# A change to a kernel

A Trainium2 kernel in raw Bass. Each change is traced through the code before it is run; then its result is given, and at the end why.

## The inputs

From the reference program:

~~~python
D_MODEL = 1024
BATCH = 1
SEQ = 2048
DEPTH = 1
DEC_BATCH = 1
DEC_SEQ = 32
PAST_LEN = 512
CHUNK = 64
Q_BLOCK = 128
ROPE_THETA = 500000.0
EPS = 1e-6
N_HEADS_A = 8
NOPE_DIM = 64
ROPE_DIM = 32
V_DIM_A = 64
Q_LORA = 384
KV_LORA = 256
N_HEADS_B = 8
N_KV_B = 2
HEAD_DIM_B = 64
ROT_DIM_B = HEAD_DIM_B // 4
N_IDX_HEADS = 8
IDX_DIM = 64
ROT_DIM_IDX = IDX_DIM // 4
TOPK_MAX = 256
D_FF = 2816
MIX_WIDTH = N_HEADS_A * V_DIM_A + N_HEADS_B * HEAD_DIM_B
IN_SIZES = (Q_LORA, KV_LORA, ROPE_DIM,
            N_HEADS_B * HEAD_DIM_B, N_KV_B * HEAD_DIM_B, N_KV_B * HEAD_DIM_B,
            N_IDX_HEADS * IDX_DIM, IDX_DIM, N_IDX_HEADS)
IN_COLS = sum(IN_SIZES)
kernel_name = "hybrid_mla_dsa_streaming_step"
_drawn_inputs = setup_inputs
def setup_inputs(seed: int = 0) -> dict:
    key = jax.random.key(seed)
    ks = jax.random.split(key, 20)
    nrm = lambda k, shape, s=1.0: jax.random.normal(k, shape, jnp.float32) * s
    gain = lambda k, n: 1.0 + 0.02 * jax.random.normal(k, (DEPTH, n), jnp.float32)
    return {
        "x_prompt": nrm(ks[0], (BATCH, SEQ, D_MODEL)),
        "x_sample": nrm(ks[1], (DEC_BATCH, DEC_SEQ, D_MODEL)),
        "cache_mla_latent": nrm(ks[2], (DEPTH, DEC_BATCH, PAST_LEN, KV_LORA)),
        "cache_mla_krope": nrm(ks[3], (DEPTH, DEC_BATCH, PAST_LEN, ROPE_DIM)),
        "cache_dsa_k": nrm(ks[4], (DEPTH, DEC_BATCH, PAST_LEN, N_KV_B, HEAD_DIM_B)),
        "cache_dsa_v": nrm(ks[5], (DEPTH, DEC_BATCH, PAST_LEN, N_KV_B, HEAD_DIM_B)),
        "cache_idx_k": nrm(ks[6], (DEPTH, DEC_BATCH, PAST_LEN, IDX_DIM)),
        "attn_norm": gain(ks[7], D_MODEL),
        "w_in": nrm(ks[8], (DEPTH, D_MODEL, IN_COLS), D_MODEL ** -0.5),
        "q_a_norm": gain(ks[9], Q_LORA),
        "w_q_b": nrm(ks[10], (DEPTH, Q_LORA, N_HEADS_A * (NOPE_DIM + ROPE_DIM)), Q_LORA ** -0.5),
        "kv_a_norm": gain(ks[11], KV_LORA),
        "w_kv_b": nrm(ks[12], (DEPTH, KV_LORA, N_HEADS_A * (NOPE_DIM + V_DIM_A)), KV_LORA ** -0.5),
        "w_o": nrm(ks[13], (DEPTH, MIX_WIDTH, D_MODEL), MIX_WIDTH ** -0.5),
        "ffn_norm": gain(ks[14], D_MODEL),
        "w_gate": nrm(ks[15], (DEPTH, D_MODEL, D_FF), D_MODEL ** -0.5),
        "w_up": nrm(ks[16], (DEPTH, D_MODEL, D_FF), D_MODEL ** -0.5),
        "w_down": nrm(ks[17], (DEPTH, D_FF, D_MODEL), D_FF ** -0.5),
        "final_norm": 1.0 + 0.02 * jax.random.normal(ks[18], (D_MODEL,), jnp.float32),
    }
def setup_inputs(seed=0):
    import zlib
    import numpy as np
    out = dict(_drawn_inputs(seed))
    spreads = {}
    factors = {'attn_norm': 2.837,
     'q_a_norm': 8.0,
     'kv_a_norm': 2.818,
     'ffn_norm': 3.908,
     'final_norm': 2.895}
    for name, (base, spread) in spreads.items():
        noise = np.random.default_rng([zlib.crc32(name.encode()), seed]).standard_normal(out[name].shape)
        drawn = base * np.exp(spread * noise) if base else spread * noise
        out[name] = __import__('jax').numpy.asarray(drawn.astype(out[name].dtype))
    for name, factor in factors.items():
        out[name] = (out[name] * factor).astype(out[name].dtype)
    return out
~~~

## The kernel

This version passes the check below. Parts that the changes do not touch are left out, as marked.

~~~python
from contextlib import ExitStack
import numpy as np
import concourse.bass as bass
from concourse import mybir
F32 = mybir.dt.float32
F32R = mybir.dt.float32r
U32 = mybir.dt.uint32
U16 = mybir.dt.uint16
BF16 = mybir.dt.bfloat16
ALU = mybir.AluOpType
ACT = mybir.ActivationFunctionType
AX = mybir.AxisListType
ts, ds = bass.ts, bass.ds
P = 128
D, SEQ, NEW, PAST = 1024, 2048, 32, 512
KD = D // P
CHUNK, THETA, EPS = 64, 500000.0, 1e-6
HA, NOPE, ROPE, VA = 8, 64, 32, 64
QL, KVL = 384, 256
HB, NKV, DH = 8, 2, 64
HI, DI = 8, 64
# ... lines 22 to 24 left out
QK = NOPE + ROPE
C_Q, C_KV, C_KR = 0, QL, QL + KVL
C_QB = C_KR + ROPE
C_KB = C_QB + HB * DH
C_VB = C_KB + NKV * DH
C_IQ = C_VB + NKV * DH
C_IK = C_IQ + HI * DI
C_IW = C_IK + DI
NCOL = C_IW + HI
R_KR = KVL
R_KB = R_KR + ROPE
R_IK = R_KB + NKV * DH
TP = SEQ // P
T = TP + 1
TPAST = PAST // P
TK = TP + TPAST + 1
LAST = TP
LASTK = TK - 1
NTOK = T * P
# ... lines 44 to 50 left out
        self.eng, self.sem, self.per = eng, sem, per
# ... lines 52 to 55 left out
        ins.then_inc(self.sem, 1)
    def done(self, ins):
        self.up(ins)
        self.eng.wait_ge(self.sem, self.base + self.n)
def split_products(pe, out, lhs, rhs, start, stop):
# ... lines 61 to 66 stand in the diff
        ctx.callback(self.clear)
    def sb(self, name, shape, dt=F32):
        return self.ctx.enter_context(self.nc.sbuf_tensor(f"{self.tag}_{name}", shape, dt))
    def ps(self, name, shape=(P, 512), dt=F32):
        return self.ctx.enter_context(self.nc.psum_tensor(f"{self.tag}_{name}", list(shape), dt))
    def sem(self, name):
        self.sems.append(self.nc.alloc_semaphore(f"{self.tag}_{name}"))
        return self.sems[-1]
# ... lines 75 to 78 left out
def project(nc, io, scr):
    with ExitStack() as ctx:
        m = Mem(nc, ctx, "pj")
        w_hi, w_lo = m.sb("w_hi", [P, KD, NCOL], F32R), m.sb("w_lo", [P, KD, NCOL], F32R)
        wqb = m.sb("wqb", [P, 3, HA * QK])
        g_attn, g_q, g_kv = m.sb("g_attn", [P, KD]), m.sb("g_q", [P, QL]), m.sb("g_kv", [P, KVL])
        rope16, rope32 = m.sb("rope16", [P, T, 2, ROT // 2]), m.sb("rope32", [P, T, 2, ROPE // 2])
        ident = m.sb("ident", [P, P])
        x, xt = m.sb("x", [P, D]), m.sb("xt", [P, KD, P])
        xt_hi, xt_lo = m.sb("xt_hi", [P, KD, P], F32R), m.sb("xt_lo", [P, KD, P], F32R)
        z, zr = m.sb("z", [P, NCOL]), m.sb("zr", [P, NCOL])
        stage = [z, zr, m.sb("stage2", [P, NCOL]), m.sb("stage3", [P, NCOL])]
        S = len(stage)
        squares = m.sb("squares", [P, D], BF16)
        squares_z = m.sb("squares_z", [P, QL], BF16)
        stat = m.sb("stat", [P, 16])
        tmp = m.sb("tmp", [P, 4, 10, ROT // 2])
        tmq = m.sb("tmq", [P, 4, HA, ROPE // 2])
        qlt = m.sb("qlt", [P, 3, P])
# ... lines 98 to 104 stand in the diff
        s_wg, s_whi, s_wlo = m.sem("w_gained"), m.sem("w_hi_done"), m.sem("w_lo_done")
        s_x, s_xt = m.sem("x_in"), m.sem("xt_in")
        s_hi, s_lo, s_sq = m.sem("xt_hi_done"), m.sem("xt_lo_done"), m.sem("x_squared")
        s_inv, s_rstd = m.sem("x_mean_inverted"), m.sem("x_rstd")
        s_zmm, s_zev = m.sem("z_products"), m.sem("z_taken")
        s_zsq, s_zinv, s_zrs = m.sem("z_squared"), m.sem("z_mean_inverted"), m.sem("z_rstd")
# ... lines 111 to 123 stand in the diff
            def load_w(k):
                if k >= S:
                    sp.wait_ge(s_wlo, k - S + 1)
                sp.dma_start(stage[k % S][:, :], io["w_in"][k * P:(k + 1) * P, :]).then_inc(s_w[k % S], 16)
# ... lines 128 to 133 left out
            for src, dst in ((io["g_q"], g_q[:, :]), (io["g_kv"], g_kv[:, :]),
                             (io["rope16"], rope16[:, :, :, :]), (io["rope32"], rope32[:, :, :, :]),
                             (io["ident"], ident[:, :]),
                             (io["w_q_b"].rearrange("(k p) n -> p k n", p=P), wqb[:, :, :])):
                sp.dma_start(dst, src).then_inc(s_const, 16)
            def load(i):
                sp.wait_ge(s_sq, i)
                sp.wait_ge(s_hi, i)
                sp.wait_ge(s_lo, i)
# ... lines 143 to 152 stand in the diff
                    r, k = slice(0, NEW), slice(LASTK * P, TK * P)
                    o, dst, n = "s_", r, NEW
                else:
                    o, dst, k, n = "p_", ts(i, P), ts(i, P), P
                for name, c, w in (("latent", C_KV, KVL), ("krope", C_KR, ROPE), ("k", C_KB, NKV * DH),
                                   ("v", C_VB, NKV * DH), ("ik", C_IK, DI)):
                    sp.dma_start(io[o + name][dst, :], zr[0:n, c:c + w]).then_inc(s_zst, 16)
                sp.dma_start(scr["krow"][k, 0:R_KB], zr[:, C_KV:C_KV + R_KB]).then_inc(s_zst, 16)
                sp.dma_start(scr["kbv"][k, :], zr[:, C_KB:C_IQ]).then_inc(s_zst, 16)
                sp.dma_start(scr["ik"][k, :], zr[:, C_IK:C_IW]).then_inc(s_zst, 16)
                sp.dma_start(scr["iw"][i, :, :], zr[:, C_IW:NCOL]).then_inc(s_zst, 16)
            load(1)
            store_z(0)
            with sp.Fori(1, LAST) as i:
                load(i + 1)
                store_q(i - 1)
                store_z(i)
            store_q(LAST - 1)
# ... lines 171 to 186 stand in the diff
                    act.wait_ge(s_zmm, 4 * i)
                act.activation(xt_hi[:, :, :], xt[:, :, :], ACT.Copy).then_inc(s_hi, 1)
            def power(i):
                act.wait_ge(s_x, 16 * i + 16)
# ... lines 191 to 196 left out
            def take_z(i, steady=False):
# ... lines 198 to 202 left out
                for c, (a, b) in enumerate(CH):
                    if c == len(CH) - 1 and not (isinstance(i, int) and i == 0):
                        take_fill(i - 1, B_QL)
# ... lines 206 to 213 left out
                if steady:
                    take_fill(i - 1, B_QA0)
                act.wait_ge(s_zinv, i + 1)
                act.activation(stat[:, 8:10], stat[:, 6:8], ACT.Sqrt).then_inc(s_zrs, 1)
            def take_fill(i, b):
                act.wait_ge(s_tr, (i + 1) * NB + b + 1)
                src = pb[BANK[b]]
                if b == B_QL:
                    out, src = qlt[:, :, :], src[:, 0:QL]
                elif b in (B_QA0, B_QA1):
# ... lines 224 to 233 stand in the diff
            def post(i, b0):
                for b in range(b0, NB):
                    take_fill(i, b)
            cut(0)
            power(0)
            for k in range(KD):
                act.wait_ge(s_wg, k + 1)
                act.activation(w_hi[:, k, :], stage[k % S][:, :], ACT.Copy).then_inc(s_whi, 1)
# ... lines 242 to 247 left out
            with act.Fori(1, LAST) as i:
                take_z(i, steady=True)
                cut(i + 1)
                post(i - 1, B_QA1)
                rstd(i + 1)
            take_z(LAST)
            post(LAST - 1, B_QA0)
            take_fill(LAST, B_QL)
            post(LAST, B_QA0)
        @block.tensor
        def _(pe):
            def z_products(i):
                pe.wait_ge(s_hi, i + 1)
                pe.wait_ge(s_lo, i + 1)
                for c, (a, b) in enumerate(CH):
# ... lines 263 to 266 left out
                    for k in range(KD):
                        mm = split_products(pe, zp[c][:, 0:b - a], (xt_hi[:, k, :], xt_lo[:, k, :]),
                                            (w_hi[:, k, a:b], w_lo[:, k, a:b]), k == 0, k == KD - 1)
                    mm.then_inc(s_zmm, 1)
            def free(i, b, frm):
# ... lines 272 to 278 stand in the diff
            def post(i):
                pe.wait_ge(s_ev, (i + 1) * NB + B_QL + 1)
                for n, b in enumerate((B_QA0, B_QA1)):
                    free(i, b, B_T0 + n)
                    for k in range(3):
# ... lines 284 to 293 stand in the diff
                    for h in range(4):
                        mm = pe.transpose(pb[BANK[b]][0:QK, h * P:(h + 1) * P], qar[:, 4 * n + h, :], ident[:, :])
                    mm.then_inc(s_tr, 1)
            def first_products():
                pe.wait_ge(s_hi, 1)
                pe.wait_ge(s_lo, 1)
                for k in range(KD):
                    pe.wait_ge(s_whi, k + 1)
                    pe.wait_ge(s_wlo, k + 1)
                    for c, (a, b) in enumerate(CH):
# ... lines 304 to 307 left out
            pe.sem_inc(s_tr, NB)
            first_products()
            pe.wait_ge(s_const, 16 * N_CONST)
            with pe.Fori(1, T) as i:
# ... lines 312 to 316 left out
        def _(dve):
            dve.sem_inc(s_qr, 1)
# ... lines 319 to 347 left out
            def z_rows(i):
                if not (isinstance(i, int) and i == 0):
                    dve.wait_ge(s_tr, i * NB + B_T0)
                    dve.wait_ge(s_zst, i * ZST)
# ... lines 352 to 358 left out
                for c, n, w, tab in ((C_KR, 1, ROPE, rope32), (C_QB, 10, DH, rope16), (C_IQ, 9, DH, rope16)):
                    r = tab.shape[-1]
                    src, dst = heads(z, c, n, w), heads(zr, c, n, w)
# ... lines 362 to 366 left out
            def rotate_qa(i):
                dve.wait_ge(s_ev, (i + 1) * NB + B_QA1 + 1)
                dve.wait_ge(s_tr, (i + 1) * NB)
# ... lines 370 to 378 left out
            def gain(k):
                dve.wait_ge(s_w[k % S], 16 * (k // S + 1))
                dve.tensor_scalar(stage[k % S][:, :], stage[k % S][:, :], g_attn[:, k:k + 1], None, ALU.mult).then_inc(s_wg, 1)
            gain(0)
            for k in range(KD):
# ... lines 384 to 387 left out
                dve.tensor_tensor(w_lo[:, k, :], stage[k % S][:, :], w_hi[:, k, :].bitcast(F32), ALU.subtract).then_inc(s_wlo, 1)
# ... lines 389 to 409 left out
def keys_and_sample(nc, io, scr, kv):
# ... lines 411 to 413 left out
    G = 2
    old, new = slice(0, PAST), slice(LASTK * P, LASTK * P + NEW)
    with ExitStack() as ctx:
        m = Mem(nc, ctx, "kt")
        wkv = m.sb("wkv", [P, 2, 2, HA, NOPE])
        ident = m.sb("ident", [P, P])
        rows, kbv = ([m.sb(f"{x}{a}", [P, w]) for a in range(2)] for x, w in (("rows", R_KB), ("kbv", 3 * P)))
# ... lines 421 to 427 left out
        qi, qa, qb = m.sb("qi", [DI, HI, NEW]), m.sb("qa", [QK, HA, NEW]), m.sb("qb", [P, HB // G, NEW])
# ... lines 429 to 437 left out
        out_a, out_b, blank = m.sb("out_a", [NEW, HA * VA]), m.sb("out_b", [P, G, DH]), m.sb("blank", [P, D // 4])
# ... lines 439 to 445 left out
        in_const, in_index, in_qi, in_iw, in_lat, in_qa = (m.sem(x) for x in ("fold_in", "index_keys_in", "qi_in", "iw_in", "lat_in", "qa_in"))
        in_wk, in_kb, in_qb, in_vb = (m.sem(x) for x in ("w_k_in", "cached_kb_in", "qb_in", "cached_vb_in"))
        s_turn, s_take = m.sem("turned"), m.sem("turned_taken")
# ... lines 449 to 451 left out
        s_vec, s_blank, s_store = m.sem("vector_steps"), m.sem("blank_ready"), m.sem("out_stored")
        s_const, s_vb = m.sem("const_in"), m.sem("vb_in")
        s_rows, s_kbv, s_ik = ([m.sem(f"{x}{a}_in") for a in range(2)] for x in ("rows", "kbv", "ik"))
# ... lines 455 to 461 left out
        def _(sp):
            sp.dma_start(ident[:, :], io["ident"]).then_inc(s_const, 16)
            for k in range(2):
                for a in range(2):
                    src = io["w_kv_b"][k * P:(k + 1) * P, :].rearrange("p (h a d) -> p a h d", a=2, d=NOPE)[:, a, :, :]
                    sp.dma_start(wkv[:, k, a, :, :], src).then_inc(s_const, 16)
            for j in range(TP):
# ... lines 469 to 471 left out
                sp.dma_start(rows[j % 2][:, :], scr["krow"][ts(j, P), :]).then_inc(s_rows[j % 2], 16)
                for half in range(2):
                    sp.dma_start(kbv[j % 2][:, 0:2 * P].rearrange("p (g c d) -> p g c d", g=NKV, c=2)[:, :, half, :],
                                 scr["kbv"][ts(j, P), 0:P].rearrange("p (g d) -> p g d", g=NKV)).then_inc(s_kbv[j % 2], 16)
                    sp.dma_start(kbv[j % 2][:, 2 * P + half * DI:2 * P + (half + 1) * DI], scr["ik"][ts(j, P), :]).then_inc(s_ik[j % 2], 16)
                sp.dma_start(kv["VB"][:, j, :], scr["kbv"][ts(j, P), P:2 * P]).then_inc(s_vb, 16)
            sp.wait_ge(s_blank, 1)
            for a in range(0, D, D // 4):
                sp.dma_start(scr["o"][LAST * P + NEW:(LAST + 1) * P, a:a + D // 4], blank[NEW:P, :]).then_inc(s_store, 16)
            sp.wait_ge(s_oat, 1)
            sp.dma_start(scr["o"][LAST * P:LAST * P + NEW, 0:HA * VA], out_a[:, :]).then_inc(s_store, 16)
            for g in range(G):
# ... lines 484 to 490 stand in the diff
        def _(pool):
            last = len(BL) - 1
            pool.dma_start(ik_kr[:, 0:last, 0:DI], blocks(io["c_ik"][old, :])).then_inc(in_index, 16)
            pool.dma_start(ik_kr[0:NEW, last, 0:DI], scr["ik"][new, :]).then_inc(in_index, 16)
# ... lines 495 to 502 stand in the diff
            pool.dma_start(lat[0:NEW, last, :], scr["krow"][new, 0:KVL]).then_inc(in_lat, 16)
            pool.dma_start(fold[:, :], io["fold32"]).then_inc(in_const, 16)
            pool.dma_start(qa[:, :, :], scr["qT"][LAST, 2, 0:QK, :, :, :].rearrange("d e h t -> d (e h) t")[:, :, 0:NEW]).then_inc(in_qa, 16)
            pool.dma_start(w_k[:, :, :], io["w_kT"]).then_inc(in_wk, 16)
# ... lines 507 to 513 stand in the diff
        @block.tensor
        def _(pe):
            def turn(src, rows_, to):
                for j, (a, w) in enumerate(BL):
                    mm = pe.transpose(to[0:rows_, a:a + w], src(j)[0:w], ident[0:w, 0:w])
                mm.then_inc(s_turn, 1)
            def turn_probs(x, to):
                for j, (a, w) in enumerate(BL):
                    mm = pe.transpose(to[0:w, j * P:(j + 1) * P], prob[x][:, a:a + w], ident[:, :])
                mm.then_inc(s_turn, 1)
            def index_product(g):
                for a, w in HALVES:
                    mm = pe.matmul(p_s[:, a:a + w], qi[:, 4 * g:4 * g + 4, :], ikr_t[0:DI, a:a + w], start=True, stop=True)
                mm.then_inc(s_index, 1)
            def add_heads():
                for a, w in HALVES:
                    for g in range(G):
                        mm = pe.matmul(p_s[:, a:a + w], fold[:, :], rel[g][:, a:a + w], start=g == 0, stop=g == G - 1)
                mm.then_inc(s_fold, 1)
            def query_latents():
                for c in range(2):
                    for h in range(HA):
                        at = (c * HA + h) * NEW
# ... lines 537 to 548 left out
            def a_values():
                for g in range(G):
                    for h in range(4):
                        at = (4 * g + h) * VA
# ... lines 553 to 555 left out
            def sample_piece(j):
# ... lines 557 to 559 left out
                if j == 1:
                    pe.wait_ge(in_qi, 32)
# ... lines 562 to 600 left out
                if j == 10:
                    for g in range(G):
                        pe.wait_ge(s_mixed, g + 1)
                        for c in range(2):
                            mm = pe.transpose(p_x[:, g * 512 + c * P:g * 512 + (c + 1) * P], mixed[:, g, c * P:(c + 1) * P], ident[:, :])
                        mm.then_inc(s_turn, 1)
                if j == 11:
# ... lines 608 to 614 stand in the diff
                            mm = pe.matmul(p_b[g][:, a:a + w], qb[g * DH:(g + 1) * DH, :, :], kb_t[g * DH:(g + 1) * DH, a:a + w], start=True, stop=True)
                        mm.then_inc(s_sb, 1)
            def sample_end():
                for g in range(G):
                    pe.wait_ge(s_exp, G + g + 1)
                    turn_probs(G + g, p_b[g])
                pe.wait_ge(in_vb, 32)
                for g in range(G):
                    pe.wait_ge(s_take, 12 + 2 * g)
                    for j, (a, w) in enumerate(BL):
                        mm = pe.matmul(p_b[g][:, 0:DH], probt[g][0:w, j, :], vb[0:w, j, g * DH:(g + 1) * DH], start=j == 0, stop=j == len(BL) - 1)
                    mm.then_inc(s_ob, 1)
            pe.sem_inc(s_tr, 2)
            pe.wait_ge(s_const, 16 * 5)
            for j in range(TP):
                pe.wait_ge(s_rows[j % 2], 16 * (j // 2 + 1))
                pe.wait_ge(s_ka, 2 * j + 1)
                for k in range(2):
                    mm = pe.transpose(p_lat[:, k * P:(k + 1) * P], rows[j % 2][:, k * P:(k + 1) * P], ident[:, :])
# ... lines 634 to 657 left out
        def _(act):
            def take(n, to, src):
                act.wait_ge(s_turn, n)
                act.activation(to, src, ACT.Copy).then_inc(s_take, 1)
            def take_probs(n, g, src):
                act.wait_ge(s_turn, n)
                w = BL[-1][1]
                act.activation(probt[g][:, 0:4, :], src[:, 0:4 * P], ACT.Copy).then_inc(s_take, 1)
                act.activation(probt[g][0:w, 4, :], src[0:w, 4 * P:5 * P], ACT.Copy).then_inc(s_take, 1)
# ... lines 667 to 669 left out
            def sample_piece(j):
# ... lines 671 to 692 left out
                if j == 11:
                    act.wait_ge(s_oa, 1)
                    act.activation(out_a[:, :], p_s[0:NEW, 0:HA * VA], ACT.Copy).then_inc(s_oat, 1)
# ... lines 696 to 700 left out
            act.sem_inc(s_lat, 1)
            act.sem_inc(s_kb, 2)
            act.sem_inc(s_v, 1)
            for j in range(TP):
# ... lines 705 to 708 left out
                act.activation(kv["KB"][0:DH, :, ts(j, P)], p_kb[0:DH, 0:3 * P].rearrange("p (a t) -> p a t", a=3), ACT.Copy).then_inc(s_kb, 1)
                act.wait_ge(s_kbl, j + 1)
                act.activation(kb_hi[DH:P, :], p_kb[DH:P, 0:3 * P], ACT.Copy).then_inc(s_kb, 1)
                act.wait_ge(s_kv, 2 * (j + 2))
                act.activation(kv["VA"][:, j, :], p_v[:, :], ACT.Copy).then_inc(s_v, 1)
# ... lines 714 to 716 left out
        def _(dve):
# ... lines 718 to 722 left out
            def minimum(x, src, mask, scale):
                dve.tensor_tensor_reduce(prob[x][:, :], src[:, 0:W], mask, scale, 3e38, ALU.add, ALU.min, negm[:, x:x + 1]).then_inc(s_min, 1)
# ... lines 725 to 738 left out
            def sample_piece(j):
# ... lines 740 to 764 left out
                if j == 9:
                    for g in range(G):
                        dve.wait_ge(s_exp, g + 1)
                        step(dve.reciprocal(rinv[:, g:g + 1], rsum[:, g:g + 1]))
                        dve.wait_ge(s_mix, G)
# ... lines 770 to 775 left out
            def sample_end():
# ... lines 777 to 787 left out
                for g in range(G):
                    dve.wait_ge(s_exp, G + g + 1)
                    step(dve.reciprocal(rinv[:, G + g:G + g + 1], rsum[:, G + g:G + g + 1]))
                for g in range(G):
                    dve.wait_ge(s_ob, g + 1)
                    dve.tensor_scalar(out_b[:, g, :], p_b[g][:, 0:DH], rinv[:, G + g:G + g + 1], None, ALU.mult).then_inc(s_obt, 1)
            dve.sem_inc(s_kbl, 1)
            dve.sem_inc(s_keys, 2)
            dve.sem_inc(s_ka, 2)
            dve.sem_inc(s_kv, 2)
            dve.sem_inc(s_kt, 2)
            for j in range(TP):
                dve.wait_ge(s_rows[j % 2], 16 * (j // 2 + 1))
                dve.wait_ge(s_kt, 2 * (j + 1))
                dve.tensor_copy(keys[:, :, NOPE:QK], rows[j % 2][:, None, R_KR:R_KB].broadcast_to([P, HA, ROPE])).then_inc(s_keys, 1)
                dve.wait_ge(s_kb, 2 * (j + 2))
                dve.tensor_tensor(kv["KB"][DH:P, :, ts(j, P)], p_kb[DH:P, 0:3 * P].rearrange("p (a t) -> p a t", a=3),
                                  kb_hi[DH:P, :].bitcast(F32).rearrange("p (a t) -> p a t", a=3), ALU.subtract).then_inc(s_kbl, 1)
                dve.wait_ge(s_kv, 2 * (j + 1) + 1)
                dve.tensor_copy(keys[:, :, 0:NOPE], p_k[:, :].rearrange("p (h d) -> p h d", h=HA)).then_inc(s_keys, 1)
                for a in range(2):
                    dve.wait_ge(s_kt, 2 * (j + 1) + a + 1)
                    dve.tensor_copy(kv["KA"][:, 4 * a:4 * a + 4, ts(j, P)], p_t[a][0:QK, :].rearrange("p (h t) -> p h t", h=4)).then_inc(s_ka, 1)
                sample_piece(j)
            sample_end()
def mix_out(nc, io, scr, head):
    with ExitStack() as ctx:
        m = Mem(nc, ctx, "mx")
        w_hi, w_lo = m.sb("w_hi", [P, KD, D], F32R), m.sb("w_lo", [P, KD, D], F32R)
        stage = [m.sb(f"stage{k}", [P, D]) for k in range(KD)]
        g_ffn, ident = m.sb("g_ffn", [P, D]), m.sb("ident", [P, P])
# ... lines 819 to 863 left out
        def _(pe):
# ... lines 865 to 875 left out
            def products(i):
                pe.wait_ge(s_ohi, 2 * (i + 2))
                pe.wait_ge(s_olo, 2 * (i + 2))
                for n in range(2):
                    pe.wait_ge(s_x1, 2 * (i + 1))
                    for k in range(KD):
                        at, to = slice(k * P, (k + 1) * P), slice(n * 512, (n + 1) * 512)
# ... lines 883 to 893 left out
            def first_products():
# ... lines 895 to 897 left out
                for k in range(KD):
                    pe.wait_ge(s_whi, k + 1)
                    pe.wait_ge(s_wlo, k + 1)
                    for n in range(2):
                        at, to = slice(k * P, (k + 1) * P), slice(n * 512, (n + 1) * 512)
# ... lines 903 to 962 left out
        def _(dve):
# ... lines 964 to 970 left out
            def split_o(i):
                for n in range(2):
                    to = slice(n * 512, (n + 1) * 512)
                    dve.wait_ge(s_ohi, 2 * (i + 1) + n + 1)
                    dve.tensor_tensor(ot_lo[:, to], p_o[n][:, :], ot_hi[:, to].bitcast(F32), ALU.subtract).then_inc(s_olo, 1)
            def residual(i):
# ... lines 977 to 980 left out
                for n in range(2):
                    to = slice(n * 512, (n + 1) * 512)
# ... lines 983 to 992 left out
            def split_h(i):
                for n in range(2):
                    to = slice(n * 512, (n + 1) * 512)
# ... lines 996 to 1014 left out
def ffn(nc, io, scr, head):
# ... lines 1016 to 1018 left out
    with ExitStack() as ctx:
        m = Mem(nc, ctx, "ff")
        h_hi, h_lo, stage = head.h_hi, head.h_lo, head.stage
# ... lines 1022 to 1027 left out
        bank = [m.ps(f"bank{a}") for a in range(8)]
# ... lines 1029 to 1053 left out
        def _(sp):
# ... lines 1055 to 1058 left out
            def free(u):
                sp.wait_ge(s_whi, u - 1)
                sp.wait_ge(s_wlo, u - 1)
            sp.dma_start(g_final[:, :], io["g_final"]).then_inc(s_const, 16)
            for gr in groups:
# ... lines 1064 to 1071 left out
                for j in range(2 * DOWN):
# ... lines 1073 to 1075 left out
                    src = io["w_down"][f * P:(f + k) * P, n * 512:(n + 1) * 512].rearrange("(f p) d -> p f d", p=P)
# ... lines 1077 to 1080 left out
        def _(pool):
# ... lines 1082 to 1085 left out
            for gr in groups:
# ... lines 1087 to 1098 left out
                for i, t in enumerate(gr.tiles):
                    pool.wait_ge(s_out, gr.y0 + i + 1)
                    rows, y = (slice(0, NEW), io["y_sample"]) if t == LAST else (slice(t * P, (t + 1) * P), io["y_prompt"])
# ... lines 1102 to 1104 left out
        def _(pe):
            def gate_up(gr, a, q):
                pe.wait_ge(s_wlo, gr.unit0 + a + 2 * q + 1)
                for x in range(gr.halves):
                    n = gr.block0 + gr.halves * (2 * q + a) + x
                    b = a if gr.halves == 1 else x
                    to = slice(x * gr.Nh, (x + 1) * gr.Nh)
                    pe.wait_ge(s_prod, n + 1)
                    for c in range(2):
                        for k in range(KD):
                            at = slice(c * D + k * P, c * D + (k + 1) * P)
# ... lines 1116 to 1118 left out
            def down(gr, n):
                nt = len(gr.tiles)
                for j, (f0, fs) in enumerate(SWEEP):
# ... lines 1122 to 1126 left out
                    for x in range(fs):
                        f = f0 + x
                        for i in range(nt):
# ... lines 1130 to 1133 left out
                            at, tok = slice(x * 512, (x + 1) * 512), slice(i * P, i * P + gr.rows(i))
# ... lines 1135 to 1154 left out
        def _(act):
# ... lines 1156 to 1160 left out
            def gate_block(gr, a, q, u, more):
                for x in range(gr.halves):
                    n = gr.block0 + gr.halves * (2 * q + a) + x
                    b = a if gr.halves == 1 else x
                    to = slice(x * gr.Nh, (x + 1) * gr.Nh)
# ... lines 1166 to 1202 left out
        def _(dve):
# ... lines 1204 to 1207 left out
            def block_product(gr, a, q):
                for x in range(gr.halves):
                    n = gr.block0 + gr.halves * (2 * q + a) + x
                    b = a if gr.halves == 1 else x
                    to = slice(x * gr.Nh, (x + 1) * gr.Nh)
# ... lines 1213 to 1217 left out
            for gr in groups:
# ... lines 1219 to 1223 left out
                for n in range(2):
                    for i in range(nt):
                        r = gr.rows(i)
                        to = x1[0:r, i, n * 512:(n + 1) * 512]
# ... lines 1228 to 1237 left out
class FfnHead:
# ... lines 1239 to 1241 left out
        self.stage = [m.sb(f"stage{a}", [P, 2 * D]) for a in range(2)]
# ... lines 1243 to 1246 left out
    def load_h(self, eng, scr, i, t, n, sem):
        for a, dst in enumerate((self.h_hi, self.h_lo)):
            src = scr["h2T"][t, :, a, :].rearrange("p (k t) -> p k t", k=KD)
            eng.dma_start(dst[:, :, i * P:i * P + n].bitcast(F32), src[:, :, 0:n]).then_inc(sem, 16)
    def load_gate_up(self, eng, io, a, q, sem):
        for n, w in enumerate(("w_gate", "w_up")):
            src = io[w].rearrange("(k p) f -> p k f", p=P)[:, :, ds(q * 2 * P + a * P, P)]
            dst = self.stage[a][:, n * D:(n + 1) * D].rearrange("p (k f) -> p k f", k=KD)
            eng.dma_start(dst, src).then_inc(sem, 16)
class FfnGroup:
# ... lines 1257 to 1270 left out
    def rows(self, i):
        return NEW if self.tiles[i] == LAST else P
class Tally:
    def __init__(self, sem, per):
        self.sem, self.first = sem, [0]
        for k in per:
            self.first.append(self.first[-1] + k)
    def at(self, n, k):
        return self.first[n] + k
    def wait(self, eng, n, k):
        if self.at(n, k) > 0:
            eng.wait_ge(self.sem, self.at(n, k))
# ... lines 1283 to 1287 left out
        self.U, self.C = len(self.units), len(self.chunks)
# ... lines 1289 to 1299 left out
    total, before, mine = sum(size for size, _ in items), 0, []
# ... lines 1301 to 1305 left out
def attend_prompt(nc, io, scr, kv):
# ... lines 1307 to 1313 left out
    with ExitStack() as ctx:
        m = Mem(nc, ctx, "at")
        qi_hi, qi_lo = m.sb("qi_hi", [P, HI, P], F32R), m.sb("qi_lo", [P, HI, P], F32R)
        qb_hi, qb_lo = m.sb("qb_hi", [P, HB, P], F32R), m.sb("qb_lo", [P, HB, P], F32R)
# ... lines 1318 to 1328 left out
        ident, fold = m.sb("ident", [P, P]), m.sb("fold", [P, VA])
# ... lines 1330 to 1341 left out
        s_const, s_zero, s_store = m.sem("const_in"), m.sem("tail_zeroed"), m.sem("out_stored")
        in_qa, in_qb, in_qi, in_iw = m.sem("qa_in"), m.sem("qb_in"), m.sem("qi_in"), m.sem("iw_in")
# ... lines 1344 to 1377 left out
        def _(sp):
            def load_qa(n):
                sp.dma_start(qa[:, :, :], scr["qT"][n, 2, 0:QK, :, :, :]).then_inc(in_qa, 16)
            def load_qb(n):
                for half in range(2):
                    sp.dma_start(qb_lo[half * DH:(half + 1) * DH, :, :].bitcast(F32), scr["qT"][n, 0, 0:DH, :, :, :]).then_inc(in_qb, 16)
            def load_qi(n):
                for half in range(2):
                    sp.dma_start(qi_lo[half * DH:(half + 1) * DH, :, :].bitcast(F32), scr["qT"][n, 1, 0:DH, :, :, :]).then_inc(in_qi, 16)
                t_iw.wait(sp, n, 0)
                sp.dma_start(iw[:, :], scr["iw"][n, :, :]).then_inc(in_iw, 16)
            def store(n, g):
                t_norm.wait(sp, n, g + 1)
                sp.dma_start(scr["o"][ts(n, P), g * 512:(g + 1) * 512], out[:, :]).then_inc(s_store, 16)
            load_qa(0)
            sp.dma_start(ident[:, :], io["ident"]).then_inc(s_const, 16)
            for half in range(2):
                sp.dma_start(fold[half * VA:(half + 1) * VA, :], io["ident"][0:VA, 0:VA]).then_inc(s_const, 16)
# ... lines 1396 to 1398 left out
            for n, t in enumerate(tiles):
# ... lines 1400 to 1405 left out
                if n + 3 < TP:
                    t_ifill.wait(sp, n + 2, HI * tiles[n + 2].U)
# ... lines 1408 to 1412 left out
            sp.wait_ge(s_store, 16 * 2 * TP)
        @block.tensor
        def _(pe):
            def stacked(out, hi, lo, keys):
                pe.matmul(out, hi, keys, start=True, stop=False)
                return pe.matmul(out, lo, keys, start=False, stop=True)
            def product(n, h, c):
# ... lines 1420 to 1427 left out
                for a in range(a0, a0 + w0, 512):
                    w = min(512, a0 + w0 - a)
                    to = p_s[t_fill.at(n, q) % 2][:, a - a0:a - a0 + w]
                    if h < HA:
# ... lines 1432 to 1438 stand in the diff
                f = units_before(t, h, u)
                t_exp.wait(pe, n, h * t.C + u // 2 + 1)
                t_pt.wait(pe, n, f - 1)
                a, w = t.units[u]
                for b in range(w // P):
                    mm = pe.transpose(p_t[t_turn.at(n, f) % 2][:, b * P:(b + 1) * P],
                                      prob[h % 2][:, a + b * P:a + (b + 1) * P], ident[:, :])
                mm.then_inc(t_turn.sem, 1)
            def add_values(n, h, u):
# ... lines 1448 to 1454 left out
                for b in range(w // P):
                    blk = a // P + b
                    if h < HA:
                        vals = kv["VA"][:, blk, h * VA:(h + 1) * VA]
                    else:
                        g = (h - HA) // (HB // NKV)
                        vals = kv["VB"][:, blk, g * DH:(g + 1) * DH]
                    side = blk % 2 * VA
                    mm = pe.matmul(p_o[side:side + VA, 0:P], vals, probt[t_turn.at(n, f) % 2][:, b, :],
                                   start=blk < 2, stop=blk + 2 >= t.blocks)
                mm.then_inc(t_pv.sem, 1)
            def fold_halves(n, g):
                t_half.wait(pe, n, (g + 1) * HA)
                rows = min(2, tiles[n].blocks) * VA
                for k in range(HA):
                    mm = pe.matmul(p_o[:, k * VA:(k + 1) * VA], halves[0:rows, k, :], fold[0:rows, :], start=True, stop=True)
                mm.then_inc(t_fold.sem, 1)
            def index_unit(n, q):
                t = tiles[n]
                a, w = t.units[q % t.U]
# ... lines 1475 to 1481 stand in the diff
            for s, (n, h) in enumerate(slots):
                t, nxt = tiles[n], after(s)
                if nxt:
                    product(*nxt, 0)
# ... lines 1486 to 1498 left out
                if t.U > 2:
# ... lines 1500 to 1510 left out
        def _(act):
            def exps(n, h):
# ... lines 1513 to 1516 left out
                for c, (a, w) in enumerate(t.chunks):
                    to = prob[h % 2][:, a:a + w]
# ... lines 1519 to 1532 left out
            def relu(n, q):
# ... lines 1534 to 1537 left out
                act.activation(rel[t_relu.at(n, q) % 2][:, 0:w], p_i[:, 0:w], ACT.Relu).then_inc(t_relu.sem, 1)
            def index_queries(n):
                act.wait_ge(in_qi, 32 * (n - 1))
                act.activation(qi_hi[:, :, :], qi_lo[:, :, :].bitcast(F32), ACT.Copy).then_inc(t_qihi.sem, 1)
            def sparse_queries(n):
                act.wait_ge(in_qb, 32 * (n + 1))
                act.activation(qb_hi[:, :, :], qb_lo[:, :, :].bitcast(F32), ACT.Copy).then_inc(t_qbhi.sem, 1)
            def take_halves(n, h):
                t_pv.wait(act, n, (h + 1) * tiles[n].U)
                t_fold.wait(act, n, h // HA)
                rows = min(2, tiles[n].blocks) * VA
                act.activation(halves[0:rows, h % HA, :], p_o[0:rows, 0:P], ACT.Copy).then_inc(t_half.sem, 1)
            def take_values(n, g):
                t_fold.wait(act, n, g + 1)
                if 2 * n + g:
                    act.wait_ge(s_store, 16 * (2 * n + g))
# ... lines 1554 to 1582 left out
        def _(pool):
            def weights(n):
                pool.wait_ge(in_iw, 16 * (n - 1))
                t_acc.wait(pool, n, 0)
                pool.tensor_scalar(iws[:, :], iw[:, :], (HI * DI) ** -0.5, None, ALU.mult).then_inc(t_iw.sem, 1)
# ... lines 1588 to 1590 left out
            def low_sparse(n):
                t_qbhi.wait(pool, n, 1)
                pool.tensor_tensor(qb_lo[:, :, :], qb_lo[:, :, :].bitcast(F32), qb_hi[:, :, :].bitcast(F32), ALU.subtract).then_inc(t_qblo.sem, 1)
            def add(n, q):
# ... lines 1595 to 1604 left out
                if h:
                    t_acc.wait(pool, n, q - t.U + 1)
                to = score[n % 2][:, a:a + w]
                base = to if h else tail[:, TAIL - w:TAIL] if u == t.U - 1 else tail[:, 0:w]
                pool.tensor_tensor(to, r, base, ALU.add).then_inc(t_acc.sem, 1)
# ... lines 1610 to 1631 left out
        def _(dve):
# ... lines 1633 to 1637 left out
            def minimum(n, h, c):
                t = tiles[n]
                s = n * H + h
                if s >= 2 and c == 0:
                    n2, h2 = slots[s - 2]
                    t_turn.wait(dve, n2, (h2 + 1) * tiles[n2].U)
# ... lines 1644 to 1658 left out
            def search(t):
                s_, h_ = score[t.n % 2][:, 0:t.W], hit[:, 0:t.W]
                def sign():
                    t_acc.wait(dve, t.n, HI * t.U)
# ... lines 1663 to 1731 left out
            def inverse(n, g):
# ... lines 1733 to 1735 left out
                at = slice(g * HA, (g + 1) * HA)
# ... lines 1737 to 1764 left out
def build(nc, io):
    def scratch(name, shape):
        return nc.dram_tensor(f"scr_{name}", list(shape), F32, kind="Internal").ap()
    scr = {
        "qT": scratch("qT", (T, 3, QK, 2, 4, P)),
        "krow": scratch("krow", (TK * P, R_KB)), "kbv": scratch("kbv", (TK * P, 2 * P)), "ik": scratch("ik", (TK * P, DI)),
        "iw": scratch("iw", (T, P, HI)), "o": scratch("o", (T * P, D)), "x1": scratch("x1", (T * P, D)),
        "h2T": scratch("h2T", (T, P, 2, D)),
    }
    project(nc, io, scr)
    with ExitStack() as ctx:
        m = Mem(nc, ctx, "kv")
        kv = {"KA": m.sb("KA", [QK, HA, SEQ]), "VA": m.sb("VA", [P, TP, HA * VA]), "KB": m.sb("KB", [P, NKV + 1, SEQ], F32R),
# ... lines 1778 to 1792 left out
def kernel(x_prompt, x_sample, cache_mla_latent, cache_mla_krope, cache_dsa_k, cache_dsa_v, cache_idx_k,
# ... lines 1794 to 1819 left out
    io = {k: nc.dram_tensor(f"in_{k}", list(a.shape), F32, kind="ExternalInput").ap() for k, a in arrays.items()}
    for name, shape, _ in OUTS:
        io[name] = nc.dram_tensor(f"out_{name}", list(shape), F32, kind="ExternalOutput").ap()
# ... lines 1823 to 1825 left out
~~~

## The check

Each version is built for the chip and then run in the instruction-level simulator with its race detector on. The run must end, and the outputs must be finite and agree with the reference within bounds. A version can fail by a data race, a semaphore race, a deadlock, NaN or inf, wrong values, a read of memory that it has not written, or a refusal by the build. The simulator fills memory that was never written with NaN and refuses most reads of bytes that still belong to an earlier tile.

## Change 1, to the kernel above

~~~diff
--- before.py
+++ after.py
@@ -61,6 +61,8 @@
     pe.matmul(out, lhs[0], rhs[0], start=start, stop=False)
     pe.matmul(out, lhs[0], rhs[1], start=False, stop=False)
     return pe.matmul(out, lhs[1], rhs[0], start=False, stop=stop)
+def stored(h):
+    return h % 2 * 4 + h // 2
 class Mem:
     def __init__(self, nc, ctx, tag):
         self.nc, self.ctx, self.tag, self.sems = nc, ctx, tag, []
@@ -98,7 +100,7 @@
         qa, qar = m.sb("qa", [P, HA, QK]), m.sb("qar", [P, HA, QK])
         qt = m.sb("qt", [P, 2, 4, P])
         turned = [qt[:, a, :, :] for a in range(2)]
-        turned += [stage[k][:, a * 512:(a + 1) * 512].rearrange("p (h q) -> p h q", h=4) for k in (2, 3) for a in range(2)]
+        turned += [stage[2][:, a * 512:(a + 1) * 512].rearrange("p (h q) -> p h q", h=4) for a in range(2)]
         zp = [m.ps(f"zp{c}") for c in range(4)]
         pb = [m.ps(f"pb{c}") for c in range(4)]
         s_const, s_gain, s_w = m.sem("const_in"), m.sem("g_attn_in"), [m.sem(f"w_rows{a}_in") for a in range(S)]
@@ -111,13 +113,14 @@
         s_zr, s_vec = m.sem("zr_done"), m.sem("vector_steps")
         s_tr, s_ev = m.sem("post_products"), m.sem("post_taken")
         s_qr = m.sem("qa_rotated")
-        s_zst, s_qst = m.sem("zr_stored"), [m.sem(f"q_stored{n}") for n in range(6)]
+        s_zst, s_qst = m.sem("zr_stored"), [m.sem(f"q_stored{n}") for n in range(4)]
         block = ctx.enter_context(nc.Block())
         N_CONST = 6
         CH = [(0, 512), (512, 1024), (1024, 1536), (1536, NCOL)]
-        B_QL, B_QA0, B_QA1, B_QB0, B_QB1, B_IQ0, B_IQ1, B_T0, B_T1 = range(9)
-        NB = 9
-        BANK = {B_QL: 0, B_QA0: 1, B_QA1: 2, B_QB0: 3, B_QB1: 0, B_IQ0: 3, B_IQ1: 0, B_T0: 1, B_T1: 2}
+        B_QL, B_QA0, B_QA1, B_QB, B_IQ, B_T0, B_T1 = range(7)
+        NB = 7
+        BANK = {B_QL: 0, B_QA0: 1, B_QA1: 2, B_QB: 3, B_IQ: 0, B_T0: 1, B_T1: 2}
+        QST = [32, 32, 16, 16]
         ZST = 9 * 16
         @block.sync
         def _(sp):
@@ -143,10 +146,13 @@
                 sp.dma_start(xt[:, :, :], io["xT"][i, :, :, :]).then_inc(s_xt, 16)
                 sp.dma_start(x[:, :], io["x"][ts(i, P), :]).then_inc(s_x, 16)
             def store_q(i):
-                for n, bank in enumerate((B_QB0, B_QB1, B_IQ0, B_IQ1, B_T0, B_T1)):
+                for n, bank in enumerate((B_QB, B_IQ)):
                     sp.wait_ge(s_ev, (i + 1) * NB + bank + 1)
-                    rows = QK if bank >= B_T0 else DH
-                    sp.dma_start(scr["qT"][i, n // 2, 0:rows, n % 2, :, :], turned[n][0:rows, :, :]).then_inc(s_qst[n], 16)
+                    for odd in range(2):
+                        sp.dma_start(scr["qT"][i, n, 0:DH, odd, :, :], turned[n][odd * DH:(odd + 1) * DH, :, :]).then_inc(s_qst[n], 16)
+                for n, bank in enumerate((B_T0, B_T1)):
+                    sp.wait_ge(s_ev, (i + 1) * NB + bank + 1)
+                    sp.dma_start(scr["qT"][i, 2, 0:QK, n, :, :], turned[2 + n][0:QK, :, :]).then_inc(s_qst[2 + n], 16)
             def store_z(i):
                 sp.wait_ge(s_zr, i + 1)
                 if isinstance(i, int) and i == LAST:
@@ -171,16 +177,16 @@
             store_z(LAST)
             store_q(LAST)
             sp.wait_ge(s_zst, T * ZST)
-            for n in range(6):
-                sp.wait_ge(s_qst[n], (T + 1) * 16)
+            for n in range(4):
+                sp.wait_ge(s_qst[n], (T + 1) * QST[n])
         @block.gpsimd
         def _(pool):
             pass
         @block.scalar
         def _(act):
             act.sem_inc(s_ev, NB)
-            for n in range(6):
-                act.sem_inc(s_qst[n], 16)
+            for n in range(4):
+                act.sem_inc(s_qst[n], QST[n])
             def cut(i):
                 act.wait_ge(s_xt, 16 * i + 16)
                 if not (isinstance(i, int) and i == 0):
@@ -224,10 +230,10 @@
                     h = 4 * (b - B_QA0)
                     out, src = qa[:, h:h + 4, :], src[:, 0:4 * QK]
                 else:
-                    rows = QK if b >= B_T0 else DH
-                    n = b - B_QB0
+                    rows = QK if b >= B_T0 else P
+                    n = b - B_QB
                     out, src = turned[n][0:rows, :, :], src[0:rows, :]
-                    act.wait_ge(s_qst[n], (i + 1) * 16)
+                    act.wait_ge(s_qst[n], (i + 1) * QST[n])
                 if b in (B_QA0, B_QL):
                     act.wait_ge(s_qr, i + 1)
                 act.activation(out, src, ACT.Copy).then_inc(s_ev, 1)
@@ -272,7 +278,7 @@
                 pe.wait_ge(s_ev, (i + 1 if frm < b else i) * NB + frm + 1)
             def turn_latent(i):
                 pe.wait_ge(s_zr, i + 1)
-                free(i, B_QL, B_IQ1)
+                free(i, B_QL, B_IQ)
                 for k in range(3):
                     mm = pe.transpose(pb[0][:, k * P:(k + 1) * P], zr[:, k * P:(k + 1) * P], ident[:, :])
                 mm.then_inc(s_tr, 1)
@@ -284,10 +290,10 @@
                         mm = pe.matmul(pb[BANK[b]][:, 0:4 * QK], qlt[:, k, :], wqb[:, k, n * 4 * QK:(n + 1) * 4 * QK],
                                        start=k == 0, stop=k == 2)
                     mm.then_inc(s_tr, 1)
-                for b, frm, c in ((B_QB0, B_IQ0, C_QB), (B_QB1, B_QL, C_QB + 4 * DH), (B_IQ0, B_QB0, C_IQ), (B_IQ1, B_QB1, C_IQ + 4 * DI)):
+                for b, frm, c in ((B_QB, B_QB, C_QB), (B_IQ, B_QL, C_IQ)):
                     free(i, b, frm)
-                    for h in range(4):
-                        mm = pe.transpose(pb[BANK[b]][:, h * P:(h + 1) * P], zr[:, c + h * DH:c + h * DH + P], ident[:, :])
+                    for pair in range(4):
+                        mm = pe.transpose(pb[BANK[b]][:, pair * P:(pair + 1) * P], zr[:, c + pair * P:c + (pair + 1) * P], ident[:, :])
                     mm.then_inc(s_tr, 1)
                 pe.wait_ge(s_qr, i + 2)
                 for n, b in enumerate((B_T0, B_T1)):
@@ -484,7 +490,8 @@
                 sp.wait_ge(s_obt, g + 1)
                 for h in range(4):
                     a = HA * VA + (4 * g + h) * DH
-                    sp.dma_start(scr["o"][LAST * P:LAST * P + NEW, a:a + DH], out_b[h * NEW:(h + 1) * NEW, g, :]).then_inc(s_store, 16)
+                    at = (h % 2 * 2 + h // 2) * NEW
+                    sp.dma_start(scr["o"][LAST * P:LAST * P + NEW, a:a + DH], out_b[at:at + NEW, g, :]).then_inc(s_store, 16)
             sp.wait_ge(s_store, 16 * (5 + 4 * G))
             sp.wait_ge(s_vb, 16 * TP)
         @block.gpsimd
@@ -495,8 +502,7 @@
             pool.dma_start(ik_kr[:, 0:last, DI:DI + ROPE], blocks(io["c_krope"][old, :])).then_inc(in_index, 16)
             pool.dma_start(ik_kr[0:NEW, last, DI:DI + ROPE], scr["krow"][new, R_KR:R_KB]).then_inc(in_index, 16)
             for g in range(G):
-                src = scr["qT"][LAST, 1, 0:DI, :, :, :].rearrange("d e h t -> d (e h) t")[:, g:HI:G, 0:NEW]
-                pool.dma_start(qi[:, 4 * g:4 * g + 4, :], src).then_inc(in_qi, 16)
+                pool.dma_start(qi[:, 4 * g:4 * g + 4, :], scr["qT"][LAST, 1, 0:DI, g, :, 0:NEW]).then_inc(in_qi, 16)
             for h in range(4):
                 pool.dma_start(iw[h * NEW:(h + 1) * NEW, :], scr["iw"][LAST, 0:NEW, G * h:G * (h + 1)]).then_inc(in_iw, 16)
             pool.dma_start(lat[:, 0:last, :], blocks(io["c_latent"][old, :])).then_inc(in_lat, 16)
@@ -507,7 +513,9 @@
             pool.dma_start(kb[:, 0:last, :], blocks(io["c_k"][old, :])).then_inc(in_kb, 16)
             pool.dma_start(kb[0:NEW, last, :], scr["kbv"][new, 0:P]).then_inc(in_kb, 16)
             for g in range(G):
-                pool.dma_start(qb[g * DH:(g + 1) * DH, :, :], scr["qT"][LAST, 0, 0:DH, g, :, 0:NEW]).then_inc(in_qb, 16)
+                for odd in range(2):
+                    pool.dma_start(qb[g * DH:(g + 1) * DH, 2 * odd:2 * odd + 2, :],
+                                   scr["qT"][LAST, 0, 0:DH, odd, 2 * g:2 * g + 2, 0:NEW]).then_inc(in_qb, 16)
             pool.dma_start(vb[:, 0:last, :], blocks(io["c_v"][old, :])).then_inc(in_vb, 16)
             pool.dma_start(vb[0:NEW, last, :], scr["kbv"][new, P:2 * P]).then_inc(in_vb, 16)
             pool.memset(blank[:, :], 0.0).then_inc(s_blank, 1)
@@ -608,7 +616,7 @@
                     pe.wait_ge(s_take, 10)
                     a_values()
                 if j == 12:
-                    pe.wait_ge(in_qb, 32)
+                    pe.wait_ge(in_qb, 64)
                     pe.wait_ge(s_oat, 1)
                     for g in range(G):
                         for a, w in HALVES:
@@ -1432,7 +1440,8 @@
                         mm = pe.matmul(to, qa[:, h, :], kv["KA"][:, h, a:a + w], start=True, stop=True)
                     else:
                         k = h - HA
-                        mm = stacked(to, qb_hi[:, k, :], qb_lo[:, k, :], kv["KB"][:, k // (HB // NKV), a:a + w])
+                        q = stored(k)
+                        mm = stacked(to, qb_hi[:, q, :], qb_lo[:, q, :], kv["KB"][:, k // (HB // NKV), a:a + w])
                 mm.then_inc(t_fill.sem, 1)
             def turn(n, h, u):
                 t = tiles[n]
@@ -1475,7 +1484,7 @@
                 if q == 0:
                     t_qilo.wait(pe, n, 1)
                 t_relu.wait(pe, n, q)
-                h = q // t.U
+                h = stored(q // t.U)
                 stacked(p_i[:, 0:w], qi_hi[:, h, :], qi_lo[:, h, :], kv["KB"][:, NKV, a:a + w]).then_inc(t_ifill.sem, 1)
             pe.wait_ge(s_const, 64)
             product(0, 0, 0)
~~~

### Trace

1. The hunks, in order.
   - `stored(h)` is new.
   - `turned` becomes two views of `qt` and two of `stage[2]`.
   - `s_qst` goes from six to four, and `QST = [32, 32, 16, 16]` is new.
   - The events become QL 0, QA0 1, QA1 2, QB 3, IQ 4, T0 5, T1 6. `NB` is 7, with new banks.
   - `store_q`, the final waits and the initial increments follow.
   - `take_fill` takes 128 rows for QB and IQ. `turn_latent` frees from `B_IQ`. `post` turns pairs.
   - In `keys_and_sample`: the `out_b` stores, the `qi` load, the `qb` loads and the `in_qb` wait of 64.
   - In `attend_prompt`: `product` and `index_unit` look heads up through `stored`.

2. Layout written. C_QB = 672 and C_IQ = 1440. Pair p turns columns c+128p to c+128p+127, so PSUM rows 0:64 are head 2p and rows 64:128 are head 2p+1. The store puts `turned[n][odd*DH:(odd+1)*DH]` at `scr["qT"][i, n, 0:DH, odd, :, :]`, so head h sits at e = h%2, slot h//2. Flattened, that is h%2*4 + h//2, which is `stored(h)`. The last columns read end at 1184 and 1952, within NCOL = 2024. Four 128-column transposes fill one 2 KiB bank, and all 128 rows are written before ACT copies them.

3. Banks. Is each one emptied before PE reuses it? `free` waits for (i+1)*7+frm+1 when frm < b, otherwise i*7+frm+1.
   - QL on bank 0 waits i*7+5, the previous tile's IQ on bank 0.
   - QB on bank 3 waits i*7+4, its own previous copy.
   - IQ on bank 0 waits (i+1)*7+1, this tile's QL.
   - QA0 and QA1 wait for the previous T0 and T1.
   - T0 and T1 wait `s_qr`, and `rotate_qa` first waits for `(i + 1) * NB + B_QA1 + 1` on `s_ev`.

   At i = 0 the initial `s_ev` of 7 meets the waits on a previous tile. ACT copies events 0 to 6 in order: QL and QA0 inside `take_z`, the rest in `post(i - 1, B_QA1)`. The banks close.

4. `zr` reuse: `dve.wait_ge(s_tr, i * NB + B_T0)` is 7i+5, which means tile i-1's events 0 to 4 are done. Those include every transpose that reads `zr`; T0 and T1 read `qar`.

5. `s_qst` counts. ACT adds 32 at first to `s_qst[0]`; tile 0's fill waits 32 and tile 1's waits 64, which is the initial 32 plus both of tile 0's stores. Tile 1's stores are gated by that fill, so no later DMA can fill the count early. The Trainium skill warns that two DMAs in flight on one semaphore make partial counts meaningless. Here each wait is for the full sum, so the warning is met. The final wait is 18*32 = 576 = 32 + 17*32. For T0 and T1 it is 18*16. These close.

6. `stage[2]` as `turned[2]` and `turned[3]`: columns 0:1024 of 2024. The last weight rows there are k = 6. The first T0 fill follows PE work issued after `first_products`, which waits `s_wlo` up to 8. Nothing else is moved onto it.

7. Sample loads. `qi` slot 4g+j takes e = g, pair j, which is head 2j+g; the removed slice `g:HI:G` gave the same head. `iw` block h holds heads 2h and 2h+1, which still agrees. `qb` slot 2*odd+j takes pair 2g+j, head 4g+2j+odd. The output reads head h from block h%2*2+h//2: h = 1 gives block 2, which is odd = 1, j = 0, head 4g+1. Four DMAs of 16 make 64. The output store count is unchanged. `qa` still has e = n and is untouched. These close.

8. `index_unit`: `h = stored(q // t.U)` is read only by the `stacked` line after it. Head 1 reads slot 4, where `load_qi` put it through the same e, h flattening. It closes.

9. `product`. The loop is `for a in range(a0, a0 + w0, 512):`, with `to = p_s[t_fill.at(n, q) % 2][:, a - a0:a - a0 + w]` inside it. The new line `q = stored(k)` stands in the `else` of that same loop body. Is `q` the fill number of the enclosing function? It is used in `to` before the new assignment on the first trip, so the left-out lines 1420 to 1427 must define it, as the fill of (h, c). On the second trip of `a`, `to` is therefore built from the overwritten `q`.

10. Does a second trip occur? `turn` waits `t_exp.wait(pe, n, h * t.C + u // 2 + 1)`, so one chunk holds two units. A unit's blocks fill one `p_t` bank, and the step of 512 with offset `a - a0` exists only for chunks wider than 512. The chunk list itself is left out. With SEQ = 2048, tiles beyond the fourth prompt tile have more than 512 columns, so such chunks arise, up to 1024 wide.

11. By hand for a tile with C = 1 and width above 512, taking fill number h*C + c. Head 9 (k = 1) has fill 9, and `stored(1)` is 4. Columns 0:512 go to buffer (first+9)%2; then `q` becomes 4 and columns 512 onward go to buffer (first+4)%2, the other buffer. Head 10 (k = 2): fill 10, `stored(2)` = 1, again the other buffer. Head 8 has fill 8 and `stored(0)` = 0, the same parity, so it is unharmed. With larger C the parity differs for some heads as well.

12. What is in the other buffer at that moment? At the top of each slot PE issues `product(*nxt, 0)` before the current slot's turning, so head 9's product is issued while head 8's scores stand in the other buffer, to be read by DVE's `minimum`. The two buffers alternate by fill, so any wait at the top of `product` is aimed at the buffer of the true `q`, last used two fills earlier. No printed line between the two trips waits for readers of the adjacent fill. PE thus writes columns 512 and up of a bank that VectorE reads, unordered. The Trainium skill's PSUM page names a TensorE write against a reader in one bank and quadrant as a collision with wrong data.

13. A second effect: the true buffer's upper half keeps an older head's finite scores, and head 8's upper half is replaced. The values would be wrong too, but that shows only when outputs are compared at the end. No count changes, since one `t_fill` increment still follows each product, so no hang arises here.

14. Weighing. The projection, scratch layout and sample path are consistent. The overwritten `q` in `product` redirects the second 512-column piece of sparse heads into the `p_s` buffer still being read. The race detector would meet that unordered write before any comparison of values. The forecast is a data race on PSUM, with wrong values as the lesser alternative.

Verdict before the run: it fails with a data race (chance of passing: 4 in 100).

### Result

The version failed with a data race.

~~~text
PsumBankConflict: PSUM bank conflict (core 0): DVE READ(at_p_s0) and the earlier PE WRITE(at_p_s0) both use PSUM bank 1, partitions 0-31, and nothing orders them: the earlier instruction is PE instruction #3138 and engine DVE is only synchronized with PE instructions through #3122.
Prior Instruction I-3927 :  PE Matmult out=[dt.float32@at_p_s0_set+512:[[1024, 128], [1, 128]]] in=[dt.float32r@kv_KB_set+512:[[6144, 128], [1, 128]], dt.float32r@at_qb_lo_set+512:[[1024, 128], [1, 128]]] start_tensor_calc=False stop_tensor_calc=True tile_size=(128, 128) tile_position=(0, 0)  update:S[at_scores_filled]++1
Current Instruction I-19549 : DVE TENSOR_TENSOR_REDUCE_ADD_MIN wait:S[at_scores_filled]>=73 out=[dt.float32@at_prob0_set:[[2048, 128], [1, 640]], dt.float32@at_st_set+12:[[72, 128], [1, 1]]] in=[dt.float32@at_p_s0_set:[[1024, 128], [1, 640]], dt.bfloat16@at_chosen_set:[[2048, 128], [1, 640]], 300000000000000000000000000000000000000, -0.125] isa_opcode=174 verify=True op_name=TENSOR_TENSOR_REDUCE_ADD_MIN rd1_en=True subdim=0 shape=CustomDveShape.TTSS imm2=0.0 row=1 perf_max=0 stateful=False 
~~~

## Trying a fix

Step 9 found it: q = stored(k) overwrites the fill number that picks the buffer in to. Steps 10 to 12 match the message: the PE write to at_p_s0 at +512, 128 columns wide, is the second trip of a 640-column chunk, and the DVE reader of columns 0:640 is not ordered after it.

~~~diff
--- before.py
+++ after.py
@@ -1441,6 +1441,6 @@
                     else:
                         k = h - HA
-                        q = stored(k)
-                        mm = stacked(to, qb_hi[:, q, :], qb_lo[:, q, :], kv["KB"][:, k // (HB // NKV), a:a + w])
+                        at = stored(k)
+                        mm = stacked(to, qb_hi[:, at, :], qb_lo[:, at, :], kv["KB"][:, k // (HB // NKV), a:a + w])
                 mm.then_inc(t_fill.sem, 1)
             def turn(n, h, u):
~~~

With the slot number under its own name, q stays the fill number on both trips, so both pieces of a chunk reach the buffer whose readers were awaited. No count or space changes. index_unit assigns h only after q // t.U is read, and its remaining line wants the stored slot. The remaining risks are a left-out use of at inside product, which is unlikely, and a layout or bank fault in the projection or sample path that the race hid. Chance of passing: 90 in 100.

The patched version passed the check.

The pass confirms that keeping `q` as the fill number closes the reported conflict; the patched version was not run on a chip. It cures the fault by a rename, adds no wait and gives up no part of the change. The forecast's "the buffer whose readers were awaited" rests on left-out waits, likely at the top of `product`. `index_unit` rebinds `h`, but has no loop around it and needs no mending.

## Why change 1 failed

A Python name rebound in a loop body keeps its new value on the next trip; the code decides this. Before the change `q` stayed the fill number, so both pieces used one buffer, likely covered by left-out waits. A chip would be harmed: the Trainium skill's PSUM page gives a collision and wrong data for a TensorE write against a VectorE read in one bank and quadrant.

The trace in hindsight. The forecast was right. Steps 9 to 12 decided it, and they hold.

They rested partly on left-out lines: where `q` is first set, the chunk list and the waits at the top of `product`. The message settles the width of 640 columns, the slot, the wrong buffer and DVE as an unordered reader.

The patched version keeps the other hunks of change 1, so the closed steps on banks, counts and head order agree with its pass.

To carry over. When an added line assigns a local name inside a loop, check every other read of the name, later on the same trip, on the next trip and after the loop, and run the second trip by hand; here the name selected a double-buffered PSUM tile.
